# A change to a kernel

A Trainium2 kernel in raw Bass. Each change is traced through the code before it is run; then its result is given, and at the end why.

## The inputs

From the reference program:

~~~python
D_MODEL = 1024
BATCH = 1
SEQ = 256
DEPTH = 2
GRID_W = 64
CTX_LEN = 256
N_MIXERS = 2
N_HYENA = (DEPTH + N_MIXERS - 1) // N_MIXERS
N_MLSTM = DEPTH // N_MIXERS
N_SUB = 3
N_MOD = 3 * N_SUB
D_FF = 2816
NORM_EPS = 1e-6
POS_BASE = 10000.0
HY_ORDER = 2
HY_SHORT = 3
HY_EMB = 33
HY_BANDS = (HY_EMB - 1) // 2
HY_FILT_HIDDEN = 64
HY_DECAY_SLOW = -math.log(1e-2) / 1.5
HY_DECAY_FAST = -math.log(1e-2) / 0.3
ML_INNER = 2 * D_MODEL
ML_HEADS = 4
ML_HEAD_DIM = ML_INNER // ML_HEADS
ML_QKV_BLOCK = 4
ML_CONV = 3
ML_CHUNK = 64
ML_NORM_EPS = 1e-5
ML_FGATE_BIAS_LO = 3.0
ML_FGATE_BIAS_HI = 6.0
kernel_name = 'hyena_mlstm_macaron_dit'
~~~

The reference program's inputs, by name, type and shape:

~~~text
x: float32 [1, 256, 1024]
c: float32 [1, 1024]
ctx: float32 [1, 256, 1024]
c_ctx: float32 [1024]
ada_w: float32 [2, 1024, 9216]
ada_b: float32 [2, 9216]
norm_g: float32 [2, 3, 1024]
final_g: float32 [1024]
ffn_w_in: float32 [2, 2, 1024, 5632]
ffn_w_out: float32 [2, 2, 2816, 1024]
hy_w_in: float32 [1, 1024, 3072]
hy_b_in: float32 [1, 3072]
hy_conv_w: float32 [1, 3, 3072]
hy_conv_b: float32 [1, 3072]
hy_f_w1: float32 [1, 33, 64]
hy_f_b1: float32 [1, 64]
hy_f_w2: float32 [1, 64, 64]
hy_f_b2: float32 [1, 64]
hy_f_w3: float32 [1, 64, 4096]
hy_f_b3: float32 [1, 4096]
hy_f_freq: float32 [1, 2, 64]
hy_log_decay: float32 [1, 2, 2, 1024]
hy_skip: float32 [1, 2, 1024]
hy_w_out: float32 [1, 1024, 1024]
hy_b_out: float32 [1, 1024]
ml_w_up: float32 [1, 1024, 4096]
ml_conv_w: float32 [1, 3, 2048]
ml_conv_b: float32 [1, 2048]
ml_w_q: float32 [1, 512, 4, 4]
ml_w_k: float32 [1, 512, 4, 4]
ml_w_v: float32 [1, 512, 4, 4]
ml_w_gate: float32 [1, 6144, 16]
ml_b_gate: float32 [1, 16]
ml_norm_g: float32 [1, 2048]
ml_skip: float32 [1, 2048]
ml_w_down: float32 [1, 2048, 1024]
~~~

## The kernel

This version passes the check below. Parts that the changes do not touch are left out, as marked.

~~~python
import math
from contextlib import ExitStack
import numpy as np
import concourse.bass as bass
from concourse import mybir
F32 = mybir.dt.float32
F32R = mybir.dt.float32r
ALU = mybir.AluOpType
ACT = mybir.ActivationFunctionType
P = 128
D = 1024
KT = D // P
# ... lines 13 to 38 left out
def column_places():
    at, n = {}, 0
    for name, k in (("norm_g", 48), ("final_g", 8), ("hy_b_in", 24), ("hy_conv_w", 72), ("hy_conv_b", 24),
                    ("hy_skip", 16), ("hy_b_out", 8), ("ml_conv_w", 48), ("ml_conv_b", 16), ("ml_norm_g", 16),
                    ("ml_skip", 16), ("ada_b", 144), ("cond", 16), ("f_freq", 2), ("f_b1", 1), ("f_b2", 1),
                    ("b_gate", 4), ("mean_w", 1), ("eps_norm", 1), ("eps_ml", 1), ("eps_filt", 1),
                    ("neg_t", 2), ("tap_mask", 2), ("one", 1), ("cond_sel", 2), ("gate_sel", 16), ("warm", 1)):
# ... lines 46 to 48 left out
def build(nc, dram):
    at, n_vec = column_places()
    with ExitStack() as ctx:
# ... lines 52 to 57 left out
        def over(name, shape, offset, dt=F32):
            return nc.alloc_sbuf_tensor_at(name, shape, dt, offset=offset)
# ... lines 60 to 72 left out
        scr_at = place[0]
        scratch = fixed("scratch", [P, 24, TOK])
        tmp_at = place[0]
        place[0] += 8192
        kst_at = place[0]
        place[0] += 32768
        vec = fixed("vec", [P, n_vec])
        mods = fixed("mods", [P, 144, 2])
        mod_cols = mods[:].rearrange("p a b -> p (a b)")
        coef_a = fixed("coef_a", [P, NSUB, KT, 2])
        coef_g = fixed("coef_g", [P, NSUB, KT, 2])
        ident = fixed("ident", [P, P])
        ones = fixed("ones", [P, P])
        cols4 = fixed("cols4", [P, 2, 4])
        cond_pad = fixed("cond_pad", [P, KT, 32])
        rnorm = fixed("rnorm", [P, 2, KT])
        assert place[0] <= nc.sbuf_usable_end, place[0] - nc.sbuf_usable_end
        def col(name, i=0, n=1):
            return vec[:, at[name] + i:at[name] + i + n]
        hidden = scratch
        silu_g = over("silu_g", [P, 2, TOK], tmp_at)
        ada_part = over("ada_part", [P, 512], tmp_at + 4096)
        cond_bc = over("cond_bc", [P, 2, D], ada_at)
        ada_w = over("ada_w", [P, 2, D], ada_at + 8192)
        ada_prod = over("ada_prod", [P, D], scr_at + FT * TOK * 4)
        nrm = scr_at + 32768
        tn = over("tn", [P, 4, TOK], nrm)
        sq = over("sq", [P, 2, TOK], nrm + 8192)
        diag = over("diag", [P, 4, P], nrm + 12288)
        sq_sum = over("sq_sum", [P, TOK], nrm + 14336)
        w3aug = over("w3aug", [P, 2, 2, 512], scr_at)
        edecay = over("edecay", [P, 2, 2, 512], scr_at + 8192)
        fsd = over("fsd", [P, 2, 2, 512], scr_at + 16384)
        dft_f = over("dft_f", [P, 2, 2, P], scr_at + 24576)
        pos = over("pos", [P, KT, LAT], scr_at + 32768)
        window = over("window", [P, 2, 2, 512], w_lo_at + 4 * BLK)
        fmlp = over("fmlp", [P, 4, 256], act_at)
# ... lines 110 to 116 stand in the diff
                  over("ada_in3", [P, 4, 512], kst_at + 16384)[:], over("ada_in4", [P, 4, 512], kst_at + 24576)[:]]
        kst = over("kst", [P, 2, 4, D], kst_at)
        hyp = scratch
        pad = over("pad", [P, 2, 2, 258], tmp_at)
        dft_h = over("dft_h", [P, 2, 2, P], act_at + 24576)
        dft_i = over("dft_i", [P, 2, 2, 256], act_at + 28672)
        zt = over("zt", [P, 2, 2, 512], act_at)
        zf = over("zf", [P, 2, 4, 512], act_at + 8192)
        pwa = over("pwa", [P, 2, 512], tmp_at)
        gb = over("gb", [P, KT, 2], tmp_at + 6144)
        pwb = over("pwb", [P, 2, 512], tmp_at + 4096)
        wg4 = over("wg4", [P, 3, IT, 4, 16], kst_at)
        w4 = over("w4", [P, 3, IT, 4], kst_at + 24576)
        v_tok = over("v_tok", [P, 4, INNER], kst_at)
        score = over("score", [P, HEADS, 2, TOK], scr_at)
        xs = over("xs", [P, IT, LAT], scr_at + 16384)
        xc_head = over("xc_head", [P, HT, TOK], scr_at + 32768)
        q_head = over("q_head", [P, HT, LAT], scr_at + 40960)
        xc = over("xc", [P, 2, TOK], scr_at + 45056)
        bd = over("bd", [P, 2, HT, 3, P], ada_at)
        zs = over("zs", [P, IT, LAT], scr_at + 32768)
        row_i = over("row_i", [P, 2, TOK], tmp_at)
        row_f = over("row_f", [P, 2, TOK], tmp_at + 4096)
        row_c = over("row_c", [P, 2, TOK], ada_at)
        row_d = over("row_d", [P, 2, TOK], ada_at + 4096)
        row_e = over("row_e", [P, 2, TOK], ada_at + 8192)
        row_g = over("row_g", [P, 2, TOK], ada_at + 12288)
        gsum = over("gsum", [P, TOK], ada_at + 12288)
        mask = over("mask", [P, 2, P], ada_at + 14336)
        pd = [over("pd0", [P, 2, TOK], tmp_at), over("pd1", [P, 2, TOK], ada_at + 4096)]
        w_comb = over("w_comb", [P, IT, 2, 16], tmp_at + 4160)
        ht = [over(f"ht{j}", [P, KT, TOK], act_at + 16384 * j)[:, :, 0:CTX] for j in range(2)]
        pt = over("pt", [P, 2, 4, P], tmp_at + 4096)
        acols = cond_pad[:].rearrange("p k c -> p (k c)")
        ym = over("ym", [P, IT, LAT], scr_at)
        out_sb = over("out_sb", [P, KT, LAT], scr_at)
# ... lines 153 to 161 left out
        ada_used, ada_evac, ada_cols, ada_mods = sem("ada_used"), sem("ada_evac"), sem("ada_cols"), sem("ada_mods")
# ... lines 163 to 174 left out
        f_pe, f_act, f_dve = sem("filter_pe"), sem("filter_act"), sem("filter_dve")
# ... lines 176 to 181 left out
        bd_loaded = [sem("bd_loaded0"), sem("bd_loaded1")]
        xm_ready, xc_step, xc_ready, xs_done = sem("xm_ready"), sem("xc_step"), sem("xc_ready"), sem("xs_done")
        m_done, m_evac, q_done, q_evac = sem("m_done"), sem("m_evac"), sem("q_done"), sem("q_evac")
        v_done, v_evac, gates_out = sem("v_done"), sem("v_evac"), sem("gates_out")
        sc_done, sc_evac, z_evac = sem("sc_done"), sem("sc_evac"), sem("z_evac")
        sel_done, row_act, row_dve = sem("sel_done"), sem("row_act"), sem("row_dve")
        rcol_done, rcol_ready, bc_done, a_dve, a_exp = (
            sem("rcol_done"), sem("rcol_ready"), sem("bc_done"), sem("a_dve"), sem("a_exp"))
        pt_done, pt_evac, pv_done, pv_evac, stat_done = (
            sem("pt_done"), sem("pt_evac"), sem("pv_done"), sem("pv_evac"), sem("stat_done"))
        hn_norm = sem("hn_norm")
        hn_std, hn_ready, hnt_done, ym_step, ym_ready = (
            sem("hn_std"), sem("hn_ready"), sem("hnt_done"), sem("ym_step"), sem("ym_ready"))
        out_ready = sem("out_ready")
        IN_BEFORE = [0, 11, 15, 26, 37, 45]
        OUT_BLOCKS = [G_FFN[0] + 22, G_HYOUT, G_FFN[1] + 22, G_FFN[2] + 22, G_MLDN, G_FFN[3] + 22]
        OUT_N = [NFO, 4, NFO, NFO, 8, NFO]
        NORM_BLOCKS = [0] + [g + n for g, n in zip(OUT_BLOCKS, OUT_N)]
        def ss_col(n, t, w):
            return ps[:, t:t + w, 0] if n else ps[:, 0, t:t + w]
        def spectrum_banks(u, part):
            return ((6, 7), (4, 0) if u == 3 else (2, 3))[part]
        def rb_bank(n):
            return 6 if n else 4
        def inv_bank(st):
            return 0 if st == 7 else 4
        SKIP_BANKS = (5, 7, 4, 6)
        ROW = {s: i + 1 for i, s in enumerate(
            ("zero", "gsum0", "gsum1", "i0", "f0", "i1", "f1", "abs", "lf", "cum0", "cum1", "cum2", "cum3", "g",
             "max0", "max1", "max2", "max3", "m"))}
        PE_F = {s: i + 1 for i, s in enumerate(
            ["mlp0", "mlp1", "taps0_0", "taps0_1",
             "taps1_0", "im0", "re0", "taps1_1", "sums0",
             "taps2_0", "im1", "re1", "taps2_1", "sums1",
             "taps3_0", "im2", "re2", "taps3_1", "sums2",
             "sums3", "im3", "re3"])}
# ... lines 218 to 232 stand in the diff
        block = ctx.enter_context(nc.Block())
        @block.sync
        def _(sp):
            def load_w(g, i=0):
                if g >= 2:
                    sp.wait_ge(w_lo_done, g - 1 + 2 * i)
                src = dram["w_stream"][g] if isinstance(i, int) else \
                    dram["w_stream"][bass.ds(g + 2 * i, 1)].rearrange("a p n -> (a p) n")
                sp.dma_start(w_raw[:, g % 2, :], src).then_inc(w_loaded[g % 2], 16)
            def load_pairs(g, n):
                with sp.Fori(0, n) as i:
                    load_w(g, i)
                    load_w(g + 1, i)
            sp.dma_start(fsmall[:], dram["fsmall"]).then_inc(s_mlp, 16)
            sp.dma_start(vec[:], dram["vec"]).then_inc(s_mlp, 16)
            def filter_unit(u):
                if u >= 2:
                    sp.wait_ge(f_pe, PE_F[f"taps{u - 2}_1"])
                    sp.wait_ge(f_act, ACT_F[f"window{u - 2}_1"])
                sp.dma_start(w3aug[0:FILT + 1, u % 2], dram["w3aug"][u]).then_inc(s_w3[u], 16)
                sp.dma_start(edecay[:, u % 2].rearrange("p d c -> p (d c)"),
                             dram["log_decay"][u].to_broadcast([P, 1024])).then_inc(s_decay[u], 16)
            filter_unit(0)
            sp.dma_start(dft_f[:], dram["dft_f"]).then_inc(s_fdft, 16)
            filter_unit(1)
            sp.dma_start(ones[:], dram["ones"]).then_inc(s_const, 16)
            sp.dma_start(ident[:], dram["ident"]).then_inc(s_const, 16)
            filter_unit(2)
            sp.dma_start(h[:], dram["tokens"]).then_inc(s_tok, 16)
            sp.dma_start(pos[:], dram["pos"]).then_inc(s_pos, 16)
            filter_unit(3)
            load_w(0)
            load_w(1)
            load_pairs(2, 22)
            load_w(46)
            sp.wait_ge(w_used, G_HYOUT)
# ... lines 269 to 298 left out
        def _(pool):
# ... lines 300 to 331 left out
        def _(act):
# ... lines 333 to 339 left out
            def squares(n, cols):
                act.activation(col("warm"), col("one"), ACT.Sqrt)
# ... lines 342 to 354 left out
            def root(n, cols):
                w = (cols.stop - cols.start) // P
                act.wait_ge(ss_done, n + 1)
                act.activation(cols4[:, 0, 0:w], ss_col(n, 0, w), ACT.Sqrt, bias=col("eps_norm")).then_inc(std_ready, 1)
            def affine(n, cols):
                if n == 0:
                    act.wait_ge(ada_mods, 2)
# ... lines 362 to 370 left out
            def ffn_in(f, cols, first_out):
# ... lines 372 to 384 left out
                if f > 0:
                    act.activation(col("warm"), col("one"), ACT.Silu)
                step(0)
                if f == 0:
                    spectrum_odd(3, 1)
                    spectrum_odd(3, 0)
                    act.activation(rnorm[:].rearrange("p o c -> p (o c)"), ps[:, 5, 16:32], ACT.Sqrt,
                                   bias=col("eps_filt")).then_inc(f_act, 1)
# ... lines 393 to 426 left out
            act.activation(cond_pad[:, :, 0:2], col("cond", 0, 16).rearrange("p (k c) -> p k c", c=2),
                           ACT.Silu).then_inc(cond_ready, 1)
            def sine(stage):
                act.wait_ge(f_dve, DVE_F[f"arg{stage}_6"])
# ... lines 431 to 433 left out
                e = edecay[:, u % 2]
                act.activation(e, e, ACT.Exp).then_inc(f_act, 1)
            def windows(u, t):
                act.wait_ge(f_act, ACT_F[f"decay{u}"])
                if u > 0:
                    act.wait_ge(f_dve, DVE_F[f"taps{u - 1}_1"])
                for dr in range(2):
                    last = act.activation(window[:, dr, t], edecay[:, u % 2, dr], ACT.Exp, scale=col("neg_t", t))
                last.then_inc(f_act, 1)
            def ada_copy(q):
                act.wait_ge(ada_used, 2 * q + 2)
                if q > 0:
                    act.wait_ge(ada_cols, q)
                act.activation(ada_part[:], ps[:, 4, :], ACT.Copy).then_inc(ada_evac, 1)
            def tap_squares(u):
                act.wait_ge(f_dve, DVE_F[f"taps{u}_1"])
                if u > 0:
                    act.wait_ge(f_pe, PE_F[f"sums{u - 1}"])
                act.activation((fsq3 if u == 3 else fsq)[:], (fk3 if u == 3 else fk)[:], ACT.Square).then_inc(f_act, 1)
            def token_squares(b):
                act.wait_ge(h_ready, 2 * b + 2)
                act.activation(sq[:] if b == 3 else hsq[:, b], h[:, 2 * b:2 * b + 2, :], ACT.Square).then_inc(f_act, 1)
            def spectrum_odd(u, part):
                act.wait_ge(f_pe, PE_F[f"{('re', 'im')[part]}{u}"])
                act.activation(kst[:, u // 2, 2 * part + 1, u % 2 * 512:u % 2 * 512 + 512], ps[:, spectrum_banks(u, part)[1], :],
                               ACT.Copy).then_inc(f_act, 1)
            sine(0)
            sine(1)
            decay(0)
            windows(0, 0)
            windows(0, 1)
            decay(1)
            for u in range(3):
                tap_squares(u)
                if u > 0:
                    decay(u + 1)
# ... lines 470 to 487 stand in the diff
                return lambda b, i: hidden[:, bass.ds(2 * b + 4 * i, 2), cols]
            def ffn(f, n, cols):
                first, rest = out_proj(n, cols, hidden_tiles(cols), lambda e, b: e.wait_ge(in_free, 2 * f + b + 1))
                ffn_in(f, cols, first)
                rest()
                squares(n + 1, cols)
            affine(0, ALLC)
            tap_squares(3)
            act.wait_ge(cond_loaded, 16)
            act.activation(cond_bc[:], cond_bc[:], ACT.Silu).then_inc(cond_rows, 1)
            ffn(0, 0, ALLC)
            affine(1, ALLC)
            def hy_in(j, i=0):
                for t in range(2):
                    tile = 2 * j + t
                    if tile == 0:
                        act.wait_ge(pad_zero, 1)
                    if t == 0:
                        act.wait_ge(w_used, G_HYIN + j + 1 + 2 * i)
                    if j > 0:
                        act.wait_ge(conv_step, 3 * (tile - 1) + 12 * i)
                    act.activation(pad[:, t, :, 1:257],
                                   ps[:, 2 * (j % 2) + t, :].rearrange("p (s n) -> p s n", s=2), ACT.Identity,
                                   bias=vec[:, bass.ds(at["hy_b_in"] + tile + 4 * i, 1)]).then_inc(pad_ready, 1)
                split_w(G_HYIN + j + 2, i)
            hy_in(0)
            hy_in(1)
            with act.Fori(0, 5) as i:
                hy_in(2, i)
                hy_in(3, i)
            for st in range(8):
                act.wait_ge(t_done, st + 1)
                if st >= 2:
                    act.wait_ge(fwd_done, 2 * st - 2)
                act.activation(zt[:, st % 2], ps[:, 6:8, :], ACT.Copy).then_inc(t_evac, 1)
                act.wait_ge(fwd_done, 2 * st + 1)
# ... lines 524 to 594 left out
            act.activation(row_c[R], row_c[R], ACT.Ln, bias=col("one")[R]).then_inc(row_act, 1)
# ... lines 596 to 618 left out
            def deviation(g):
                act.wait_ge(stat_done, 8 * (g + 1))
                act.activation(acols[:, 152 + 4 * g:156 + 4 * g],
                               acols[:, 64 + 8 * g:72 + 8 * g].rearrange("p (a b) -> p a b", b=2)[:, :, 1],
                               ACT.Sqrt, bias=col("eps_ml")).then_inc(hn_std, 1)
# ... lines 624 to 668 left out
        def _(dve):
# ... lines 670 to 684 left out
            def ada_bias(q):
                dve.wait_ge(ada_cols, q + 1)
                b = vec[:, bass.ds(at["ada_b"] + 4 * q, 4)].rearrange("p (a b) -> p a b", b=1)
                dve.tensor_tensor(mods[:, bass.ds(4 * q, 4), :], ps[:, 5, 0:8].rearrange("p (a b) -> p a b", b=2),
                                  b.to_broadcast([P, 4, 2]), ALU.add).then_inc(ada_mods, 1)
# ... lines 690 to 699 left out
            def biased(t, n):
                m = mods[:, t:t + n, :]
                b = col("ada_b", t, n).rearrange("p (a b) -> p a b", b=1).to_broadcast([P, n, 2])
                return dve.tensor_tensor(m, m, b, ALU.add)
            def scales(n):
                if n == 0:
                    dve.wait_ge(ada_mods, ADA_PAIRS)
# ... lines 707 to 710 left out
                g = col("norm_g", 8 * n, 8).rearrange("p (a b) -> p a b", b=1).to_broadcast([P, KT, 2])
                dve.scalar_tensor_tensor(coef_a[:, n], mods[:, 24 * n + 8:24 * n + 16, :], 1.0, g,
                                         ALU.add, ALU.mult).then_inc(coef_a_ready, 1)
# ... lines 714 to 732 left out
            def scaled(n, cols, final=False):
# ... lines 734 to 737 left out
                def lo(k):
                    dve.wait_ge(uhi_ready, 8 * n + k + 1)
                    if n == 0 and k == 4:
                        dve.wait_ge(f_pe, PE_F["sums2"])
                    for c, cd in SEQS:
                        if c.start >= cols.start:
                            last = dve.scalar_tensor_tensor(act_lo[:, k, c], tn[:, k % 4, c],
                                                            mods[:, 24 * n + k, cd:cd + 1],
                                                            act_hi[:, k, c].bitcast(F32), ALU.add, ALU.subtract)
                    last.then_inc(u_ready, 1)
                for k in range(KT):
                    if final:
                        dve.scalar_tensor_tensor(out_sb[:, k, :], h[:, k, cols], col("final_g", k), ps[:, rb, cols],
# ... lines 751 to 763 left out
            def add_squares(n, m, cols):
# ... lines 765 to 767 left out
                dve.tensor_tensor(sq_sum[:, cols], sq[:, 0, cols] if m == 1 else sq_sum[:, cols],
                                  sq[:, m % 2, cols], ALU.add).then_inc(sq_added, 1)
# ... lines 770 to 798 left out
            def out_proj(o, cols):
# ... lines 800 to 818 left out
                def rest(c0=None):
# ... lines 820 to 835 left out
                    for m in range(KT):
                        dve.wait_ge(y_done, 8 * o + m + 1)
                        for c, cd in SEQS:
                            if c.start >= cols.start:
                                last = dve.scalar_tensor_tensor(h[:, m, c], ps[:, m, c], coef_g[:, o, m, cd:cd + 1],
                                                                h[:, m, c], ALU.mult, ALU.add)
# ... lines 842 to 844 left out
                        if m >= 2:
                            add_squares(o + 1, m - 1, cols)
                return first, rest
            def ffn(f, n, cols, c0=0, n_ada=0, between=None):
                first, rest = out_proj(n, cols)
                if n_ada:
                    dve.wait_ge(cond_rows, 1)
                ffn_in(f, cols, first, c0, n_ada, between)
                rest(c0 + 4 * NFI if n_ada == NFI else None)
            dve.memset(cond_pad[:], 0.0).then_inc(cond_zero, 1)
            dve.memset(fmlp[FILT:FILT + 1, 3, :], 1.0).then_inc(f_dve, 1)
            dve.wait_ge(s_mlp, 32)
            two_pi = 2 * math.pi
            c1 = 6.28125
            c2 = float(np.float32(np.round((two_pi - c1) * 2 ** 22) / 2 ** 22))
            c3 = float(np.float32(two_pi - c1 - c2))
            pi32 = float(np.nextafter(np.float32(math.pi), np.float32(0)))
            magic = 1.5 * 2 ** 23
            X, N = fmlp[0:FILT, 0, :], fmlp[0:FILT, 1, :]
            for stage in range(2):
                n = DVE_F[f"arg{stage}_0"] - 1
                dve.wait_ge(f_pe, PE_F[f"mlp{stage}"])
                bias = col("f_b1" if stage == 0 else "f_b2")[0:FILT]
                dve.tensor_scalar(X, ps[0:FILT, 2, 0:256], bias, col("f_freq", stage)[0:FILT],
                                  ALU.add, ALU.mult).then_inc(f_dve, 1)
                dve.wait_ge(f_dve, n + 1)
                dve.tensor_scalar(N, X, 1.0 / two_pi, magic, ALU.mult, ALU.add).then_inc(f_dve, 1)
                dve.wait_ge(f_dve, n + 2)
                dve.tensor_scalar(N, N, magic, None, ALU.subtract).then_inc(f_dve, 1)
                dve.wait_ge(f_dve, n + 3)
                dve.scalar_tensor_tensor(X, N, -c1, X, ALU.mult, ALU.add).then_inc(f_dve, 1)
                dve.wait_ge(f_dve, n + 4)
                dve.scalar_tensor_tensor(X, N, -c2, X, ALU.mult, ALU.add).then_inc(f_dve, 1)
                dve.wait_ge(f_dve, n + 5)
                dve.scalar_tensor_tensor(X, N, -c3, X, ALU.mult, ALU.add).then_inc(f_dve, 1)
                dve.wait_ge(f_dve, n + 6)
# ... lines 881 to 887 stand in the diff
                                         ALU.mult, ALU.mult).then_inc(f_dve, 1)
            def sum_diff(u):
                dve.wait_ge(f_dve, DVE_F[f"taps{u}_1"])
                if u > 0:
                    dve.wait_ge(f_pe, PE_F[f"re{u - 1}"])
                k = fk3 if u == 3 else fk
                dve.tensor_tensor(fsd[:, 1], k[:, 0], k[:, 1], ALU.subtract).then_inc(f_dve, 1)
                dve.tensor_tensor(fsd[:, 0], k[:, 0], k[:, 1], ALU.add).then_inc(f_dve, 1)
            def spectrum_out(u, part):
                dve.wait_ge(f_act, ACT_F[f"{('re', 'im')[part]}{u}"])
                even = ps[:, spectrum_banks(u, part)[0], :]
                k = kst[:, u // 2, 2 * part:2 * part + 2, u % 2 * 512:u % 2 * 512 + 512]
                dve.tensor_tensor(k[:, 0], even, k[:, 1], ALU.add)
                dve.tensor_tensor(k[:, 1], even, k[:, 1], ALU.subtract).then_inc(f_dve, 1)
            def add_taps(u):
                dve.wait_ge(f_act, ACT_F[f"squares{u}"])
                q = fsq3 if u == 3 else fsq
                dve.tensor_tensor(q[:, 0], q[:, 0], q[:, 1], ALU.add).then_inc(f_dve, 1)
                dve.wait_ge(f_dve, DVE_F[f"half{u}"])
                dve.tensor_tensor(q[:, 0, 0], q[:, 0, 0], q[:, 0, 1], ALU.add).then_inc(f_dve, 1)
            def add_token_squares(b):
                dve.wait_ge(f_act, ACT_F[f"hsq{b}"])
                dve.tensor_tensor(hsq[:, b - 1], hsq[:, b - 1], sq[:] if b == 3 else hsq[:, b], ALU.add).then_inc(f_dve, 1)
            taps(0, 0)
            taps(0, 1)
            for u in range(3):
                sum_diff(u)
# ... lines 915 to 934 stand in the diff
            scales(0)
            taps(3, 1)
            scaled(0, ALLC)
            split_w(1)
            sum_diff(3)
            add_taps(3)
            def fold_filter_norm():
                spectrum_out(3, 1)
                spectrum_out(3, 0)
                dve.wait_ge(f_act, ACT_F["std"])
                rn = rnorm[:].rearrange("p o c -> p (o c)")
                dve.tensor_tensor(col("hy_skip", 0, 16), col("hy_skip", 0, 16), rn, ALU.mult).then_inc(f_dve, 1)
                dve.reciprocal(rn, rn).then_inc(f_dve, 1)
                dve.wait_ge(f_dve, DVE_F["rstd"])
                for first in (at["hy_conv_w"], at["hy_conv_w"] + 24, at["hy_conv_w"] + 48, at["hy_conv_b"]):
                    w = vec[:, first + 8:first + 24]
                    last = dve.tensor_tensor(w, w, rn, ALU.mult)
                last.then_inc(f_dve, 1)
            ffn(0, 0, ALLC, c0=0, n_ada=NFI, between=fold_filter_norm)
            norm(1, ALLC)
            split_w(G_HYIN + 1)
            dve.memset(pad[:], 0.0).then_inc(pad_zero, 1)
            def conv(dst, t, w0, wn, b0, tile, i, per, step_sem):
                def c(first):
                    return vec[:, bass.ds(first + tile + per * i, 1)]
                n = 3 * tile + 3 * per * i
                dve.tensor_scalar(dst, pad[:, t, :, 1:257], c(w0 + wn), c(b0), ALU.mult, ALU.add).then_inc(step_sem, 1)
                dve.wait_ge(step_sem, n + 1)
                dve.scalar_tensor_tensor(dst, pad[:, t, :, 0:256], c(w0), dst, ALU.mult, ALU.add).then_inc(step_sem, 1)
                dve.wait_ge(step_sem, n + 2)
                dve.scalar_tensor_tensor(dst, pad[:, t, :, 2:258], c(w0 + 2 * wn), dst,
                                         ALU.mult, ALU.add).then_inc(step_sem, 1)
            def hy_in(j, i=0):
                for t in range(2):
                    tile = 2 * j + t
                    dve.wait_ge(pad_ready, tile + 1 + 4 * i)
# ... lines 971 to 980 left out
            dve.wait_ge(f_dve, DVE_F["folded"])
            hy_in(0)
            for u in range(4):
                dve.wait_ge(k_skip, u + 1)
                k = kst[:, u // 2, 0:2, u % 2 * 512:u % 2 * 512 + 512]
                dve.tensor_tensor(k, k, ps[:, SKIP_BANKS[u], :].rearrange("p (a n) -> p a n", a=1).to_broadcast([P, 2, 512]),
                                  ALU.add).then_inc(k_folded, 1)
            gates(1)
            dve.wait_ge(coef_g_ready, 2)
            b_out = col("hy_b_out", 0, 8).rearrange("p (a b) -> p a b", b=1).to_broadcast([P, KT, 2])
            own(dve.tensor_tensor(gb[:], coef_g[:, 1], b_out, ALU.mult))
            dve.wait_ge(hy_step, steps[0])
            for m in range(KT):
                for c, cd in SEQS:
                    ins = dve.tensor_scalar(h[:, m, c], h[:, m, c], gb[:, m, cd:cd + 1], None, ALU.add)
# ... lines 996 to 1002 left out
            def butterfly(st):
# ... lines 1004 to 1006 left out
                dve.tensor_tensor(z[:, :, 0], ps[:, 0:2, :], z[:, :, 1], ALU.add)
                dve.tensor_tensor(z[:, :, 1], ps[:, 0:2, :], z[:, :, 1], ALU.subtract).then_inc(fwd_evac, 1)
            def pointwise(st):
# ... lines 1010 to 1025 left out
                dve.tensor_tensor(zi, zi, pwb[:], ALU.add).then_inc(pw_done, 1)
# ... lines 1027 to 1050 left out
            def gate_weights():
# ... lines 1052 to 1057 left out
                for kind in range(3):
                    ins = dve.tensor_tensor(wg4[:, kind, :, 0:2], wg4[:, kind, :, 0:2], wg4[:, kind, :, 2:4], ALU.add)
                ins.then_inc(comb_step, 1)
                dve.wait_ge(comb_step, 2)
                for kind in range(3):
                    ins = dve.tensor_tensor(wg4[:, kind, :, 0], wg4[:, kind, :, 0], wg4[:, kind, :, 1], ALU.add)
                ins.then_inc(comb_step, 1)
                dve.wait_ge(comb_step, 3)
                dve.tensor_tensor(w_comb[:, :, 0], wg4[:, 0, :, 0], wg4[:, 1, :, 0], ALU.add)
# ... lines 1067 to 1072 left out
            for j in range(8):
# ... lines 1074 to 1084 left out
                for t in range(2):
                    tile = 2 * j + t
                    dve.wait_ge(xc_ready, tile + 1)
                    dve.tensor_scalar(xs[:, tile, :], xc_head[:, tile % HT, LATC], col("ml_skip", tile), None,
# ... lines 1089 to 1097 left out
            for dr in range(2):
                dve.tensor_scalar(row_i[R, dr], ps[R, 4 + 2 * dr, :], col("b_gate", 2 * dr)[R], None,
                                  ALU.add).then_inc(row_dve, 1)
                dve.tensor_scalar(row_f[R, dr], ps[R, 5 + 2 * dr, :], col("b_gate", 2 * dr + 1)[R], None,
                                  ALU.add).then_inc(row_dve, 1)
# ... lines 1103 to 1121 left out
            scans(row_d, row_f, None, ALU.add, ("cum0", "cum1", "cum2", "cum3"))
# ... lines 1123 to 1128 left out
            dve.tensor_tensor(row_d[R], row_d[R], row_e[R], ALU.add).then_inc(row_dve, 1)
# ... lines 1130 to 1147 left out
            def gate_heads(g, halves):
                dve.wait_ge(z_evac, 8)
                for half in halves:
                    c0 = 8 * g + 4 * half
                    for ct in range(c0, c0 + 4):
                        dve.wait_ge(hnt_done, (ct | 1) + 1)
                        dve.scalar_tensor_tensor(ym[:, ct, :], ps[:, 2 + ct // 2 % 4, ct % 2 * 256:ct % 2 * 256 + 256],
                                                 col("ml_norm_g", ct), xs[:, ct, :], ALU.mult, ALU.add).then_inc(ym_step, 1)
                    dve.wait_ge(ym_step, c0 + 4)
                    dve.tensor_tensor(ym[:, c0:c0 + 4], ym[:, c0:c0 + 4], zs[:, c0:c0 + 4], ALU.mult).then_inc(ym_ready, 1)
            for it in range(8):
# ... lines 1159 to 1174 left out
                dve.tensor_tensor(qn[:, 1:2], qn[:, 1:2], qn_b, ALU.add).then_inc(a_dve, 1)
# ... lines 1176 to 1184 left out
                dve.scalar_tensor_tensor(p[:, 0, :], p[:, 1, :], rd[:, 1:2], p[:, 0, :], ALU.mult, ALU.add).then_inc(a_dve, 1)
# ... lines 1186 to 1205 left out
        def _(pe):
            def keep_warm(bank, n):
                for _ in range(n):
                    mm = pe.matmul(ps[0:32, bank, 0:256], cond_pad[:, 0, :],
                                   cond_pad[:].rearrange("p k c -> p (k c)"), start=True, stop=True)
                return mm
# ... lines 1212 to 1251 left out
                    for k in range(KT):
                        mm = pe.matmul(ps[:, 2 + t, cols], wl[1][:, k, c[t]], act_hi[:, k, cols],
                                       start=False, stop=k == KT - 1)
                mm.then_inc(w_used, 1)
            def ada_half(q, s):
                if s == 0 and (not isinstance(q, int) or q > 0):
                    pe.wait_ge(ada_evac, q)
                j = 2 * q + s
                pe.wait_ge(ada_loaded[j % 5], 16 * (j // 5 + 1))
                for k in range(4):
                    mm = pe.matmul(ps[32 * k:32 * k + 32, 4, :], cond_pad[:, 4 * s + k, :], ada_in[j % 5][:, k, :],
                                   start=s == 0, stop=s == 1)
                mm.then_inc(ada_used, 1)
            def ada_pair(q):
                ada_half(q, 0)
                ada_half(q, 1)
            def ada_turn(q):
                pe.wait_ge(ada_evac, q + 1)
                if not isinstance(q, int) or q > 0:
                    pe.wait_ge(ada_mods, q)
                for t in range(4):
                    mm = pe.matmul(ps[:, 5, 2 * t:2 * t + 2], ada_part[:, t * P:t * P + P], col("cond_sel", 0, 2),
                                   start=True, stop=True)
                mm.then_inc(ada_cols, 1)
            def square_sums(n, cols):
                w = (cols.stop - cols.start) // P
                def column(t, x, start):
                    c = slice(cols.start + t * P, cols.start + t * P + P)
                    return pe.matmul(ss_col(n, t, 1), x[:, c], col("mean_w"), start=start, stop=not start)
                for t in range(w):
                    if w == 4 and t == 0:
                        pe.wait_ge(sq_half, n)
                    elif t == w - 2:
                        pe.wait_ge(sq_ready, 8 * n)
                    column(t, sq[:, 1], True)
                pe.wait_ge(sq_added, 6 * n)
                for t in range(w):
# ... lines 1289 to 1299 stand in the diff
                w = (cols.stop - cols.start) // P
                pe.matmul(ps[:, rb_bank(n), cols], ones[:], diag[:, 0:w, :], start=True, stop=True).then_inc(rb_ready, 1)
            def skip_rows(u):
                if u == 0:
                    pe.wait_ge(f_dve, DVE_F["skip"])
                for ct in range(4):
                    mm = pe.matmul(ps[:, SKIP_BANKS[u], ct * P:ct * P + P],
                                   col("hy_skip", 4 * u + ct).to_broadcast([P, P]), ident[:], start=True, stop=True)
                mm.then_inc(k_skip, 1)
            def chain(n, cols):
                pe.wait_ge(h_ready, 8 * n + 6)
                if n == 1:
                    keep_warm(5, 1).then_inc(w_used, 1)
                    skip_rows(0)
                else:
                    keep_warm(5, 3).then_inc(w_used, 1)
                square_sums(n, cols)
                if n == 1:
                    skip_rows(1)
                else:
                    keep_warm(7, 2)
                rms_rows(n, cols)
                if n == 1:
                    skip_rows(2)
                else:
                    keep_warm(7, 2)
            def ffn_in(f, n, cols):
                g0 = G_FFN[f]
                def step(p, i=0):
                    pe.wait_ge(silu_done, NFI * f + p + i)
                    if p == 1 and f == 0:
                        pe.wait_ge(f_act, ACT_F["im3"])
                    in_block(g0 + 2 * p, i, 0, cols)
                    pe.wait_ge(mul_done, NFI * f + p + i)
                    in_block(g0 + 2 * p + 1, i, 2, cols, frees=p == NFI - 1)
                in_pair(g0, cols, n)
                if f == 0:
                    pe.wait_ge(ada_mods, 4)
                    sums(3)
# ... lines 1339 to 1344 left out
            def out_proj(o, cols, between=None):
                g0, nb = OUT_BLOCKS[o], OUT_N[o]
                f = {0: 0, 2: 1, 3: 2, 5: 3}.get(o)
                if o == 0:
                    pe.wait_ge(f_act, ACT_F["std"])
# ... lines 1350 to 1399 left out
            keep_warm(7, 1)
            pe.wait_ge(s_mlp, 32)
            pe.matmul(ps[0:FILT, 2, 0:256], fsmall[0:EMB, 0:FILT], fsmall[0:EMB, FILT:FILT + 256],
                      start=True, stop=True).then_inc(f_pe, 1)
            keep_warm(7, 8)
            pe.wait_ge(f_act, ACT_F["sin0"])
            pe.matmul(ps[0:FILT, 2, 0:256], fsmall[0:FILT, FILT + 256:FILT + 320], fmlp[0:FILT, 2, :],
                      start=True, stop=True).then_inc(f_pe, 1)
            def taps(u, t):
                if u == 0:
                    pe.wait_ge(f_act, ACT_F["sin1"])
                elif t == 0:
                    pe.wait_ge(f_dve, DVE_F[f"taps{u - 1}_0"])
                else:
                    pe.wait_ge(f_dve, DVE_F[f"im{u - 1}"])
                pe.wait_ge(s_w3[u], 16)
                for dr in range(2):
                    mm = pe.matmul(ps[:, 2 * t + dr, :], fmlp[0:FILT + 1, 3, t * P:t * P + P],
                                   w3aug[0:FILT + 1, u % 2, dr], start=True, stop=True)
                mm.then_inc(f_pe, 1)
            def spectrum(u, part):
                pe.wait_ge(f_dve, DVE_F[("sum", "diff")[part] + str(u)])
                if u == 0:
                    pe.wait_ge(s_fdft, 16)
                for t in range(2):
                    mm = pe.matmul(ps[:, spectrum_banks(u, part)[t], :], dft_f[:, part, t, :], fsd[:, part, t], start=True, stop=True)
                mm.then_inc(f_pe, 1)
            def sums(u):
                pe.wait_ge(f_dve, DVE_F[f"all{u}"])
                for ct in range(4):
                    c = 16 + 4 * u + ct
                    mm = pe.matmul(ps[:, 5, c:c + 1], (fsq3 if u == 3 else fsq)[:, 0, 0, ct * P:ct * P + P], col("one"),
                                   start=True, stop=True)
                mm.then_inc(f_pe, 1)
            keep_warm(7, 8)
            taps(0, 0)
            taps(0, 1)
            for u in range(3):
# ... lines 1438 to 1455 stand in the diff
                if j >= 2:
                    pe.wait_ge(pad_ready, 2 * j - 2 + 4 * i)
                in_block(G_HYIN + j, i, 2 * (j % 2), ALLC)
            in_pair(G_HYIN, ALLC, 1)
            skip_rows(3)
            with pe.Fori(0, 5) as i:
                hy_in(2, i)
                hy_in(3, i)
            def turn(st):
                o, s, c = st // 4, st // 2 % 2, st % 2
                if o == 0:
                    pe.wait_ge(conv_step, 24)
                else:
                    pe.wait_ge(z_done, st - 3)
                if st > 0:
                    pe.wait_ge(t_evac, st)
                else:
                    pe.wait_ge(k_folded, 4)
                for t in range(2):
                    for ct in range(4):
                        n = slice(s * 256 + t, s * 256 + 256, 2)
                        mm = pe.transpose(ps[:, 6 + t, ct * P:ct * P + P], hyp[:, 4 * c + ct, n], ident[:])
                mm.then_inc(t_done, 1)
            def forward(st):
                pe.wait_ge(t_evac, st + 1)
                if st == 0:
                    pe.wait_ge(s_dft, 32)
                for t in (1, 0):
                    if st > 0 and t == 0:
                        pe.wait_ge(fwd_evac, st)
                    for part in range(2):
                        mm = pe.matmul(ps[:, 2 * t + part, :], dft_h[:, part, t, :], zt[:, st % 2, t, :],
                                       start=True, stop=True)
                    mm.then_inc(fwd_done, 1)
            def inverse(st):
                pe.wait_ge(pw_done, st + 1)
# ... lines 1492 to 1572 left out
            for r in (2, 3, 0, 1):
                if r == 0:
                    pe.wait_ge(sc_evac, HEADS)
                mm = pe.matmul(ps[R, 4 + r, :], col("gate_sel", 4 * r, 4), gsum[:], start=True, stop=True)
# ... lines 1577 to 1689 left out
def lay_out(x, c, ctx, c_ctx, ada_w, ada_b, norm_g, final_g, ffn_w_in, ffn_w_out, hy_w_in, hy_b_in, hy_conv_w,
# ... lines 1691 to 1739 left out
    vec[:, at["mean_w"]] = 1.0 / D
# ... lines 1741 to 1746 left out
    vec[:, at["one"]] = 1.0
# ... lines 1748 to 1789 left out
~~~

## The check

Each version is built for the chip and then run in the instruction-level simulator with its race detector on. The run must end, and the outputs must be finite and agree with the reference within bounds. A version can fail by a data race, a semaphore race, a deadlock, NaN or inf, wrong values, a read of memory that it has not written, or a refusal by the build. The simulator fills memory that was never written with NaN and refuses most reads of bytes that still belong to an earlier tile.

## Change 1, to the kernel above

~~~diff
--- before.py
+++ after.py
@@ -110,7 +110,7 @@
         fk = over("fk", [P, 2, 2, 512], act_at + 4096)
         hsq = over("hsq", [P, 3, 2, TOK], act_at + 12288)
         fsq = over("fsq", [P, 2, 2, 512], act_at + 24576)
-        fk3 = over("fk3", [P, 2, 2, 512], scr_at)
+        fk3 = over("fk3", [P, 2, 2, 512], scr_at)[:].rearrange("p t d n -> p d t n")
         fsq3 = over("fsq3", [P, 2, 2, 512], scr_at + 8192)
         fsmall = over("fsmall", [P, 384], tmp_at)
         ada_in = [ada_raw[:, 0], ada_raw[:, 1], over("ada_in2", [P, 4, 512], w_hi_at + 4 * BLK)[:],
@@ -218,15 +218,15 @@
         ACT_F = {s: i + 1 for i, s in enumerate(
             ["sin0", "sin1", "decay0", "window0_0", "window0_1", "decay1",
              "squares0", "window1_0", "im0", "window1_1", "re0",
-             "squares1", "decay2", "window2_0", "im1", "window2_1", "re1",
-             "squares2", "decay3", "window3_0", "im2", "window3_1", "re2", "hsq0", "hsq1", "hsq2",
-             "hsq3", "squares3", "im3", "re3", "std"])}
+             "squares1", "decay2", "window2_0", "im1", "window2_1", "re1", "hsq0", "hsq1", "hsq2",
+             "squares2", "decay3", "window3_0", "hsq3", "im2", "window3_1", "re2",
+             "squares3", "im3", "re3", "std"])}
         DVE_F = {s: i + 1 for i, s in enumerate(
             ["ones_row"] + [f"arg{g}_{k}" for g in range(2) for k in range(7)]
             + ["taps0_0", "taps0_1", "diff0", "sum0", "half0", "all0", "im0",
                "taps1_0", "re0", "taps1_1", "diff1", "sum1", "half1", "all1", "im1",
-               "taps2_0", "re1", "taps2_1", "diff2", "sum2", "half2", "all2", "im2",
-               "taps3_0", "hadd0", "hadd1", "re2", "taps3_1", "diff3", "sum3", "half3", "all3", "im3",
+               "taps2_0", "re1", "taps2_1", "diff2", "sum2", "half2", "all2", "taps3_0", "hadd0", "im2",
+               "hadd1", "hadd2", "re2", "taps3_1", "diff3", "sum3", "half3", "all3", "im3",
                "re3", "skip", "rstd", "folded"])}
         A_STEPS = 9
         R = slice(0, HEADS)
@@ -470,18 +470,19 @@
                 windows(u + 1, 0)
                 if u == 2:
                     ada_copy(2)
+                    token_squares(3)
                 spectrum_odd(u, 1)
                 windows(u + 1, 1)
                 spectrum_odd(u, 0)
+                if u == 1:
+                    token_squares(0)
+                    token_squares(1)
+                    token_squares(2)
                 if u < 2:
                     ada_copy(u)
-            act.activation(col("warm"), col("one"), ACT.Sqrt)
-            token_squares(0)
-            token_squares(1)
-            token_squares(2)
-            token_squares(3)
             split_w(0)
             ada_copy(3)
+            act.activation(col("warm"), col("one"), ACT.Sqrt)
             root(0, ALLC)
             split_w(1)
             def hidden_tiles(cols):
@@ -881,7 +882,7 @@
                 dve.tensor_scalar(X, X, pi32, -pi32, ALU.min, ALU.max).then_inc(f_dve, 1)
             def taps(u, t):
                 dve.wait_ge(f_act, ACT_F[f"window{u}_{t}"])
-                dve.wait_ge(f_pe, PE_F[f"taps{u}_{1 if u == 3 else t}"])
+                dve.wait_ge(f_pe, PE_F[f"taps{u}_{t}"])
                 k = fk3 if u == 3 else fk
                 dve.tensor_tensor(k[:, 0, t], ps[:, 2 * t, :], window[:, 0, t], ALU.mult)
                 dve.scalar_tensor_tensor(k[:, 1, t], ps[:, 2 * t + 1, :], col("tap_mask", t), window[:, 1, t],
@@ -915,20 +916,25 @@
                 if u > 0:
                     ada_bias(u - 1)
                 add_taps(u)
-                spectrum_out(u, 1)
-                if u == 2:
+                if u == 1:
                     dve.wait_ge(s_tok, 16)
                     dve.wait_ge(s_pos, 16)
                     for m in range(KT):
                         dve.tensor_tensor(h[:, m, LATC], h[:, m, LATC], pos[:, m, :], ALU.add).then_inc(h_ready, 1)
-                taps(u + 1, 0)
                 if u == 2:
+                    taps(3, 0)
                     add_token_squares(1)
+                    spectrum_out(2, 1)
                     add_token_squares(3)
-                spectrum_out(u, 0)
-                if u < 2:
+                    dve.wait_ge(f_dve, DVE_F["hadd1"])
+                    dve.tensor_tensor(hsq[:, 0], hsq[:, 0], hsq[:, 2], ALU.add).then_inc(f_dve, 1)
+                    ada_bias(2)
+                    spectrum_out(2, 0)
+                else:
+                    spectrum_out(u, 1)
+                    taps(u + 1, 0)
+                    spectrum_out(u, 0)
                     taps(u + 1, 1)
-            ada_bias(2)
             split_w(0)
             rms_diag(0, ALLC)
             ada_bias(3)
@@ -1289,11 +1295,11 @@
                     mm = column(t, sq_sum, False)
                 mm.then_inc(ss_done, 1)
             def token_square_sums():
-                pe.wait_ge(f_dve, DVE_F["hadd1"])
+                pe.wait_ge(f_dve, DVE_F["hadd2"])
                 for t in range(4):
-                    for i in range(4):
-                        mm = pe.matmul(ss_col(0, t, 1), hsq[:, i // 2 * 2, i % 2, t * P:t * P + P], col("mean_w"),
-                                       start=i == 0, stop=i == 3)
+                    for i in range(2):
+                        mm = pe.matmul(ss_col(0, t, 1), hsq[:, 0, i, t * P:t * P + P], col("mean_w"),
+                                       start=i == 0, stop=i == 1)
                 mm.then_inc(ss_done, 1)
             def rms_rows(n, cols):
                 pe.wait_ge(diag_ready, n + 1)
@@ -1438,18 +1444,21 @@
                 taps(u + 1, 0)
                 spectrum(u, 1)
                 spectrum(u, 0)
-                taps(u + 1, 1)
                 if u < 2:
+                    taps(u + 1, 1)
                     ada_pair(u)
-                sums(u)
+                    sums(u)
                 ada_turn(u)
                 if u > 0:
                     ada_pair(u + 1)
             token_square_sums()
             ada_turn(3)
+            taps(3, 1)
             pe.wait_ge(s_const, 32)
             rms_rows(0, ALLC)
-            keep_warm(7, 3)
+            pe.wait_ge(ada_mods, 4)
+            sums(2)
+            keep_warm(7, 1)
             ffn_in(0, 0, ALLC)
             out_proj(0, ALLC)
             def hy_in(j, i=0):
~~~

### Trace

1. The diff, in order:
   - `fk3` becomes a permuted view at scr_at: memory order p t d n, indexed p d t n.
   - `ACT_F`: hsq0..2 move after re1, and hsq3 after window3_0.
   - `DVE_F`: taps3_0, hadd0, im2, hadd1, hadd2, re2; hadd2 is new.
   - ACT loop: the token_squares calls move into it, and the warm Sqrt moves after `ada_copy(3)`.
   - DVE `taps`: unit 3 waits for `taps3_{t}`.
   - DVE loop: the h/pos adds move to u=1. In u=2, `taps(3, 0)` leads, a third hsq add appears, and `ada_bias(2)` moves in.
   - PE token sums: two matmuls per column into bank 0, waiting on hadd2.
   - PE loop: `taps(3, 1)` moves after `ada_turn(3)`, and `sums(2)` moves after `rms_rows` and `ada_mods` 4. keep_warm drops from 3 to 1.

2. PE counts. `PE_F` is not edited. The new issue order is taps3_0, im2, re2 in u=2, then taps3_1, sums2 and, inside ffn_in, sums3. The dictionary lists sums1, taps3_0, im2, re2, taps3_1, sums2, sums3. u=0 gives taps1_0, im0, re0, taps1_1, sums0, also as listed. Every name matches its increment.

3. ACT counts. u=0: squares0, window1_0, im0, window1_1, re0. u=1: squares1, decay2, window2_0, im1, window2_1, re1, hsq0, hsq1, hsq2. u=2: squares2, decay3, window3_0, hsq3, im2, window3_1, re2. Then squares3, im3, re3, std. `ada_copy` increments `ada_evac` only. The table is identical.

4. DVE counts. u=1: diff1, sum1, half1, all1, im1, taps2_0, re1, taps2_1; the h adds use `h_ready`. u=2: diff2, sum2, half2, all2, taps3_0, hadd0, im2, hadd1, hadd2, re2. After the loop: taps3_1, diff3, sum3, half3, all3. The table agrees.

5. Does early `taps(3, 0)` overwrite weights in use? `w3aug` and `fk3` share scr_at..+8192. w3aug[0] is bytes 0..4095 and w3aug[1] is 4096..8191. Under the old layout, `k[:, 1, 0]` sat at 4096 and would hit unit 3's weights. Now t=0 holds d=0 at 0 and d=1 at 2048, all inside w3aug[0], last read by PE taps2_1. The wait on taps3_0 is a later PE count. t=1 fills 4096..8191 and waits for taps3_1, the last reader. Closed.

6. Is the permuted view legal? `k[:, 0, t]` is a plain row. `k[:, 0]` is [P, 2, 512] with step 1024. `tap_squares(3)` reads [P, 2, 2, 512], three free dims, with partitions still in dim 0. The Trainium skill's SBUF page describes an operand by four step/count pairs and a channel count taken from dim 0; this fits. The `[:]` on it is legal for an AP, as `ada_in` entries are indexed likewise. fsq3 keeps d, t, n order, and `add_taps` adds over d and then t.

7. Token squares. ACT waits `h_ready` 2, 4, 6, then 8. The eight increments come in DVE's u=1 pass before `spectrum_out(1, 1)`, after s_tok and s_pos. SP issues those loads after `filter_unit(2)`, which needs only taps0_1 and window0_1, so no cycle. hsq occupies act_at+12288..24575. fk ends at 12288 and fsq starts at 24576, so both stay live beside it safely. sq is scr_at+40960..45055, directly above pos (ends 40960) and below diag.

8. Token additions. hadd0 makes hsq0+hsq1. hadd1 makes hsq2+sq after f_act hsq3. The third add waits hadd1, which also covers hadd0, and writes hsq[0]. PE waits hadd2, then sums i=0,1 with start at i==0 and stop at i==1. All eight k tiles are counted once. Bank 0 held taps3_0; DVE read it before hadd2, so no bank conflict.

9. Banks 2 and 3. PE `taps(3, 1)` waits f_dve im2. That DVE step waited for ACT im2, so both readers are finished. DVE `taps(3, 1)` reads before `scaled(0)`. in_pair's act_hi comes through ACT from tn that `scaled` produces, so ffn writes to banks 2 and 3 follow that read.

10. Bank 5. `ada_bias(2)` reads columns 0:8. After `ada_turn(2)`, PE goes to bank 4 (pair 3), then bank 0 (sums), and `ada_turn(3)` waits `ada_mods` 3. `ada_bias(3)` reads while PE is in banks 2, 3 and 4. `sums(2)` waits `ada_mods` 4, so the collision the Trainium skill's PSUM page describes is shut out.

11. Does late `sums(2)` lose fsq? fsq starts at act_at+24576, eight KiB into the second 16 KiB half. The definitions of act_hi and act_lo are left out. The guard `if n == 0 and k == 4: dve.wait_ge(f_pe, PE_F["sums2"])` sits in `lo`, after the act_hi write for k, and matches act_lo being that half: tile 4 at 16384+8192. ACT's `tap_squares(3)` also waits sums2, and writes fsq3 elsewhere. fmlp row 3 is read by taps3_1, before rb_ready on PE, so the act_hi writes come after. hsq[0] is likewise read before rb_ready.

12. Bank 7 for `keep_warm(7, 1)`: its old content, re2, is read by ACT. DVE `spectrum_out(2, 0)` waits f_act re2 and precedes `ada_bias(3)`, and PE has waited `ada_mods` 4. Closed.

13. Is there a cycle?
   - PE: turn2 needs ada_evac 3 (ACT after window3_0) and ada_mods 2 (start of DVE u=2). Pair 3 follows, then hadd2.
   - DVE: hadd2 needs hsq3 and im2, and ACT reaches both without anything later from PE than im2. `ada_bias(2)` needs turn2, already issued before the hadd2 wait.
   - turn3 needs ada_evac 4, which needs ada_used 8 and ada_cols 3, then ada_mods 3; all are earlier.
   - taps3_1 needs im2. rms_rows needs root, after ss_done. sums2 needs all2 and ada_bias(3), which precedes DVE's taps3_1 wait and `lo(4)`. No loop forms.

14. Overlays with weights. `ada_copy(3)` still precedes ACT `split_w(1)`, so the ada_in2 read of j=7 finishes first. DVE `taps(3, 1)` still precedes DVE `split_w(1)`, with the `u_ready` waits of `scaled(0)` on later DVE work between them, protecting `window`. kst[1] covers ada_in3 and ada_in4, whose reads for j=3 and 4 end in PE's u=1, before im2. The warm Sqrt writes only its own column.

15. No fault survives. The riskiest access is fk3's t=0 write over w3aug, closed by the new layout and by `PE_F[f"taps{u}_{t}"]`. Next is fsq under a delayed `sums(2)`, closed by the k==4 guard, with the unseen act placement as the remaining doubt. The forecast is a pass.

Verdict before the run: it passes the check (chance of passing: 90 in 100).

### Result

The version passed the check. It also gave the right result on a Trainium2 chip.

## Why change 1 passed

A near version deadlocked:

~~~text
DeadlockException: Deadlock detected!
simulate(): machine quiescent with 51 timeline(s) still parked — deadlock:
  core 0 I-1870: parked on SemWait { wait: SyncWait { sync_type: semaphore, id: 161, ant_name: Some("filter_pe"), wait_mode: sem_ge_imm, wait_value: Some(18), wait_reg: None }, receive_overhead_ns: 7 }
  core 0 I-4390: parked on SemWait { wait: SyncWait { sync_type: semaphore, id: 163, ant_name: Some("filter_dve"), wait_mode: sem_ge_imm, wait_value: Some(42), wait_reg: None }, receive_overhead_ns: 29 }
[cut]
~~~

From that version to this one:

~~~diff
--- before.py
+++ after.py
@@ -111,5 +111,5 @@
         hsq = over("hsq", [P, 3, 2, TOK], act_at + 12288)
         fsq = over("fsq", [P, 2, 2, 512], act_at + 24576)
-        fk3 = over("fk3", [P, 2, 2, 512], scr_at)
+        fk3 = over("fk3", [P, 2, 2, 512], scr_at)[:].rearrange("p t d n -> p d t n")
         fsq3 = over("fsq3", [P, 2, 2, 512], scr_at + 8192)
         fsmall = over("fsmall", [P, 384], tmp_at)
@@ -883,5 +883,5 @@
             def taps(u, t):
                 dve.wait_ge(f_act, ACT_F[f"window{u}_{t}"])
-                dve.wait_ge(f_pe, PE_F[f"taps{u}_{1 if u == 3 else t}"])
+                dve.wait_ge(f_pe, PE_F[f"taps{u}_{t}"])
                 k = fk3 if u == 3 else fk
                 dve.tensor_tensor(k[:, 0, t], ps[:, 2 * t, :], window[:, 0, t], ALU.mult)
~~~

The tightest place is DVE's `taps(3, 0)`, which runs before the hsq additions as it did before the change, while PE now issues `taps(3, 1)` only after `token_square_sums()`.

In the near version the DVE wait for unit 3 was always `taps3_1`, which is 18 in `PE_F`. PE was held at `DVE_F["hadd2"]`, which is 42. DVE could not reach hadd2 without passing 18, and PE could not issue the 18th increment without seeing 42. The message shows these two waits parked: `filter_pe` 18 and `filter_dve` 42.

Here `PE_F[f"taps{u}_{t}"]` asks for only taps3_0, count 15, which PE issues earlier.

That weaker wait is safe because of the permuted `fk3`. In the old layout `k[:, 1, 0]` began at scr_at+4096, inside `w3aug[1]`, which PE's later `taps(3, 1)` still reads. Now t=0 fills bytes 0 to 4095, the unit-2 weights, last read by taps2_1 (13). The t=1 half fills 4096 to 8191 and waits for 18. The old layout with the weaker wait was not run; by the code that write would always come before the weight read, because PE waits for hadd2 ahead of `taps(3, 1)`, so PE would read filter taps in place of weights.

The deciding rule, a cycle of two in-order waits plus the byte overlap, comes from the code and the message.

The trace in hindsight. The forecast was right. Step 5 decided it: it placed both t halves over `w3aug`, found the old layout's hit on unit 3's weights, and matched each half to its wait. Step 13 covered the order of PE and DVE around hadd2, but did not spell out that the old wait for taps3_1 would close a cycle with it; the near version's message shows that cycle. Step 11 rested on the left-out placement of `act_hi` and `act_lo`, inferred from the `k == 4` guard. The pass with the race detector settles that doubt for the simulator, and the chip run gave the right result.

To carry over. When a producer is moved behind a wait for work that its consumer's engine does later, recount every wait inside the consumer for a cycle; if a wait is then weakened, check in bytes that what it protected is no longer overwritten.
